# A change to a kernel

A Trainium2 kernel in raw Bass. Each change is traced through the code before it is run; then its result is given, and at the end why.

## The inputs

From the reference program:

~~~python
D_MODEL = 1024
BATCH = 1
SEQ = 512
DEPTH = 1
N_MEM = 256
GM_GROUPS = 4
GM_DIM = 128
GM_CHUNK = 128
GM_WIDTH = GM_GROUPS * GM_DIM
DN_HEADS = 4
DN_DK = 128
DN_DV = 128
DN_CHUNK = 64
CONV_W = 4
DN_QK = DN_HEADS * DN_DK
DN_V = DN_HEADS * DN_DV
MIX_WIDTH = GM_WIDTH + DN_V
D_FF = 4 * D_MODEL
XA_HEADS = 4
XA_DIM = D_MODEL // XA_HEADS
EPS = 1e-6
IN_SIZES = (GM_WIDTH, GM_WIDTH, DN_QK, DN_QK, DN_V, DN_V, DN_HEADS, DN_HEADS)
D_IN = 2 * GM_WIDTH + 2 * DN_QK + 2 * DN_V + 2 * DN_HEADS
CONV_WIDTH = D_MODEL
CONV_K = 3
HEAD_DIM = 64
N_Q_HEADS = 8
N_KV_HEADS = 2
GQA_GROUP = N_Q_HEADS // N_KV_HEADS
WINDOW = 128
BLOCK = WINDOW
ROPE_THETA = 10000.0
Q_WIDTH = N_Q_HEADS * HEAD_DIM
KV_WIDTH = N_KV_HEADS * HEAD_DIM
D_FF_2 = 2816
FFN_CONV_K = 3
EPS_2 = 1e-5
IN_SIZES_2 = (CONV_WIDTH, CONV_WIDTH, CONV_WIDTH, Q_WIDTH, KV_WIDTH, KV_WIDTH, D_MODEL, D_MODEL)
IN_WIDTH = sum(IN_SIZES_2)
IN_SPLITS = tuple(int(c) for c in np.cumsum(IN_SIZES_2)[:-1])
def setup_inputs(seed=0):
    out = dict(first_inputs(seed))
    for name, value in second_inputs(seed + 1).items():
        if name != "x":
            out[name + "_2"] = value
    return out
def setup_inputs(seed=0):
    import zlib
    import numpy as np
    out = dict(_drawn_inputs(seed))
    spreads = {}
    factors = {'gm_ln_g': 7.479,
     'gm_ln_b': 6.807,
     'gm_bs': 5.257,
     'dn_onorm': 5.26,
     'norm_xa': 8.0,
     'norm_mem': 8.0,
     'norm_mix_w_2': 2.923,
     'b_attn_out_2': 43.984,
     'sinks_2': 51.584,
     'norm_ffn_w_2': 13.571,
     'ffn_conv_b_2': 18.792,
     'norm_final_w_2': 8.255,
     'norm_ffn': 7.991,
     'b_in_2': 3.647}
    for name, (base, spread) in spreads.items():
        noise = np.random.default_rng([zlib.crc32(name.encode()), seed]).standard_normal(out[name].shape)
        drawn = base * np.exp(spread * noise) if base else spread * noise
        out[name] = __import__('jax').numpy.asarray(drawn.astype(out[name].dtype))
    for name, factor in factors.items():
        out[name] = (out[name] * factor).astype(out[name].dtype)
    return out
~~~

## The kernel

This version passes the check below. Parts that the changes do not touch are left out, as marked.

~~~python
from contextlib import ExitStack
import numpy as np
import concourse.bass as bass
from concourse import mybir
F32 = mybir.dt.float32
F32R = mybir.dt.float32r
I32 = mybir.dt.int32
ALU = mybir.AluOpType
ACT = mybir.ActivationFunctionType
AXIS_X = mybir.AxisListType.X
P = 128
D = 1024
KT = D // P
S = 512
NC = S // P
M = 256
MC = M // P
H = 4
XD = D // H
XT = XD // P
FF = 4 * D
FT = FF // P
F2T = 2816 // P
TAPS1, TAPS2 = 4, 3
PAD = TAPS1 - 1
EPS, EPS_2 = 1e-6, 1e-5
QH, KVH, HD = 8, 2, 64
QT = QH * HD // P
MASKED = -1e30
FFN_PARTS = [(k, min(k + KT, FT)) for k in range(0, FT, KT)]
FFN2_PARTS = [(k, min(k + KT, F2T)) for k in range(0, F2T, KT)]
SLOTS = 4
LEAD = SLOTS - 1
FRONT = 3
EARLY = 3
WARM = 11
BANKS = 4
A_INPUT, A_MEMORY, A_CROSS, A_FFN, A_SECOND, A_FFN2, A_FINAL, A_LAST = range(8)
B_MIX, B_CROSS, B_FFN, B_CONV, B_ATTN, B_MERGED, B_FFN2 = 0, 1, 2, 6, 7, 8, 9
HALVES = {"down2a": (A_FINAL, slice(0, S // 2)), "down2b": (A_LAST, slice(S // 2, S))}
HALF_OF = dict(HALVES.values())
KEPT = KT
ON_DVE = (A_INPUT, *HALF_OF)
def weight_order():
    out = []
    def add(name, n, k0=0, k1=KT):
        out.append((name, n, k0, k1))
# ... lines 48 to 59 left out
            add(name, n)
    for k0, k1 in FFN_PARTS:
        for n in range(k0, k1):
            add("ffn_w1", n)
        for n in range(KT):
            add("ffn_w2", n, k0, k1)
    for n in range(QT):
        add("q2", n)
    add("k2", 0)
    add("v2", 0)
    for n in range(KT):
        add("cc2", n)
        add("cx2", n)
        add("cb2", n)
    for n in range(KT):
        add("gc2", n)
        add("conv_out2", n)
    for n in range(KT):
        add("ga2", n)
        add("attn_out2", n, 0, QT)
    for n in range(KT):
        add("mix2", n)
# ... lines 82 to 89 left out
VALUE_BLOCKS = KT // 2
WEIGHTS = weight_order()
N_PROJ = len(WEIGHTS)
N_LOADS = N_PROJ - KEPT
FIRST_EXTRA = N_LOADS - (KEPT - SLOTS)
PROJ = {(name, n, k0): j for j, (name, n, k0, k1) in enumerate(WEIGHTS)}
COLUMNS = {}
# ... lines 97 to 104 left out
N_COLUMNS = sum(n for _, n in COLUMNS.values())
ROWS = {}
for _name, _n in (("gm_bs", H * P), ("a_log", H), ("dt_bias", H)):
    ROWS[_name] = (sum(n for _, n in ROWS.values()), _n)
N_ROWS = sum(n for _, n in ROWS.values())
LEVELS = P.bit_length() - 1
EYE, ONES, UPPER, BOUND, BAND = 0, 1, 2, 3, 4
HALF = P // 2
BLOCKS = [slice(r * HALF, (r + 1) * HALF) for r in range(2)]
LEVEL0 = 6
EYE_BLOCKS = LEVELS - 1
N_MATRICES = LEVEL0 + (EYE_BLOCKS + 2) // 2
def constant_matrices():
    j, i = np.indices((P, P))
    before = np.where(i > j, 0.0, MASKED)
    own = np.where(i <= j, 0.0, MASKED)
    out = [np.eye(P), np.ones((P, P)), j <= i, np.where(j <= i, 0.0, MASKED), before, own]
    j, i = j[:, :HALF] % HALF, i[:, :HALF]
    for level in range(LEVELS - 1):
        b = 1 << level
        out.append((i // (2 * b) == j // (2 * b)) & (i // b % 2 == 1) & (j // b % 2 == 0))
    out.append(i == j)
    out.append(np.zeros((P, N_MATRICES * P - sum(m.shape[1] for m in out))))
    return np.concatenate([np.asarray(m, np.float32) for m in out], axis=1)
PAIRS = [(n, g, pair) for n in range(NC) for pair in range(QT // 2) for g in range(KVH)]
PER_BLOCK = KVH * QT // 2
TURNED = QT + 1
def interleave(main, filler, main_steps, filler_steps):
    for i, _ in enumerate(main):
        if (i + 1) * filler_steps // main_steps > i * filler_steps // main_steps:
            next(filler, None)
    for _ in filler:
        pass
def schedule():
    out, done, split = [], set(), [0]
    def add(kind, n=0):
        out.append((kind, n))
    def split_ahead(j):
        while split[0] < min(j + LEAD + 1, N_LOADS) and (split[0] < SLOTS or split[0] - SLOTS in done or (
                split[0] >= FIRST_EXTRA and PROJ["gate2", F2T - 1, 0] in done)):
            add("split", split[0])
            split[0] += 1
    def project(name, n, k0=0, ka=None, kb=None):
        j = PROJ[name, n, k0]
        ka, kb = WEIGHTS[j][2] if ka is None else ka, WEIGHTS[j][3] if kb is None else kb
        if j < FRONT:
            done.add(j)
            return
        split_ahead(j)
        add("mm", (j, ka, kb))
        if kb == WEIGHTS[j][3]:
            done.add(j)
    def first_split(j):
        add("split", j)
        split[0] = j + 1
    aside, convolved, normed_heads = [], [], []
    def halves_and_aside(name, n):
        project(name, n, kb=KT // 2)
        while convolved:
            add("shape", convolved.pop(0))
        if aside:
            aside.pop(0)()
        yield
        project(name, n, ka=KT // 2)
        if aside:
            aside.pop(0)()
    def conv_qkv(n):
        yield from halves_and_aside("qkv", n)
        if n in (0, H):
            yield
        add("conv", n)
        convolved.append(n)
        yield
    def gates():
        project("logits", 0)
        yield
        add("logits")
        yield
        add("rates")
        yield
        add("decays")
        yield
        add("mix_bias")
        yield
    def scaled(h):
        add("norms", h)
        normed_heads.append(h)
# ... lines 192 to 217 left out
    def memory_norm():
        for t in range(KT):
            add("square", (A_MEMORY, t))
        yield
        add("root", A_MEMORY)
        yield
        add("row", A_MEMORY)
# ... lines 225 to 238 left out
    def recurrence():
        for c in range(NC):
            add("fresh", c)
            if c:
                yield
            add("state", c)
            yield
# ... lines 246 to 299 left out
    def beside_recurrence():
        yield from filler
        yield from memory_keys_and_values()
# ... lines 303 to 308 left out
    for _ in memory:
        pass
    def normed(g, t):
        add("stage", (g, t))
        add("square", (g, t))
    def begin_between(tiles, g):
        for (name, n), step in zip(tiles, ("root", "row")):
            project(name, n)
            add(step, g)
# ... lines 318 to 322 left out
    def attend_out(h):
        for d in range(XT):
            add("attend_out", h * XT + d)
            add("b", (B_CROSS, h * XT + d))
# ... lines 327 to 357 left out
    for p, (k0, k1) in enumerate(FFN_PARTS):
        if k1 == FT:
            add("tables")
        for n in range(k0, k1):
            if n >= 2:
                project("ffn_w1", n)
            add("relu", n)
            add("b", (B_FFN + p, n - k0))
        for n in range(KT):
            project("ffn_w2", n, k0)
            add("residual", (("ffn_w2", k0), n))
            if k1 == FT:
                normed(A_SECOND, n)
                add("square2", n)
    begin_between([("q2", n) for n in range(2)], A_SECOND)
    for n in range(TURNED):
        if n >= 2:
            project(*(("q2", n) if n < QT else ("k2", 0)))
        add("leave_q", n)
        if n:
            add("rotate", n - 1)
        if n < QT:
            add("normed", n)
    project("v2", 0)
    add("rotate", QT)
    add("value")
    for n in range(QT, KT):
        add("normed", n)
    def window_attention():
        for g in range(KVH):
            add("scores", g)
        yield
        for count in range(0, len(PAIRS), KVH):
            for g in range(KVH):
                if count + KVH + g < len(PAIRS):
                    add("scores", count + KVH + g)
            yield
            for g in range(KVH):
                add("turn_probs", count + g)
            yield
            if (count + KVH) % PER_BLOCK == 0:
                add("attended", count // PER_BLOCK)
                yield
    def conv_branch():
        for n in range(KT):
            project("cc2", n)
            add("cc", n)
            if n == 0:
                add("value_turn")
            yield
            project("cx2", n)
            add("cx", n)
            yield
            project("cb2", n)
            add("cb", n)
            add("b", (B_CONV, n))
            yield
        for n in range(KT):
            project("gc2", n)
            add("gate_c", n)
            yield
            project("conv_out2", n)
            add("conv_out", n)
            yield
    interleave(conv_branch(), window_attention(), 5 * KT, NC * (2 * QT // 2 + 1) + 1)
    for t in range(QT):
        add("b", (B_ATTN, t))
    for n in range(KT):
        project("ga2", n)
        add("gate_a", n)
        project("attn_out2", n)
# ... lines 429 to 468 left out
SCHEDULE = schedule()
PLACE = {}
# ... lines 471 to 473 left out
    def __init__(self, handle, kind, per):
        self.handle, self.before, self.total = handle, {}, 0
        for n in PLACE[kind]:
            self.before[n] = self.total, per(n)
            self.total += per(n)
    def at(self, n=0, i=None):
        base, count = self.before[n]
        i = count if i is None else i
        assert 1 <= i <= count
        return self, base + i
class Landing:
    def __init__(self, handle):
        self.handle = handle
    def at(self, times=1):
        return self, 16 * times
class Waits:
    def __init__(self, engine):
        self.engine, self.seen = engine, {}
    def wait_ge(self, signal, value):
        if value > self.seen.get(signal, 0):
            self.seen[signal] = value
            self.engine.wait_ge(signal.handle, value)
class Turns:
    def __init__(self, size, table):
        self.slot, self.before = {}, {}
        held, last, at = [None] * size, [None] * size, 0
        for kind, n in SCHEDULE:
# ... lines 501 to 511 left out
def temp_turns(kind, n):
# ... lines 513 to 538 left out
    if kind == "tables":
        return [("+", ("angle", 0)), ("+", ("turns", 0)), ("-", ("angle", 0)), ("-", ("turns", 0))]
    if kind == "relu":
        return [("+", ("relu", n))]
    if kind == "b" and B_FFN <= n[0] < B_CONV:
        return [("-", ("relu", (n[0] - B_FFN) * KT + n[1]))]
    if kind == "rotate":
        return [("+", ("other", n)), ("-", ("other", n))]
    if kind == "value":
        return [("+", ("value", 0))]
    if kind == "value_turn":
        return [("-", ("value", 0))]
    if kind == "cc":
        return [("+", ("cc", n))]
# ... lines 553 to 573 left out
def square_turns(kind, n):
    if kind == "square" and n[1]:
        return [("+", ("square", n)), ("-", ("square", n))]
    if kind == "square2" and n:
        return [("+", ("square2", n)), ("-", ("square2", n))]
    if kind == "shape" and n < 2 * H:
        return [("+", ("unit", n))]
    if kind == "sums":
        return [("-", ("unit", n)), ("-", ("unit", H + n))]
    if kind == "out_square":
        return [(act, ("out", h)) for h in (2 * n, 2 * n + 1) for act in "+-"]
    return []
# ... lines 586 to 596 left out
    if kind in ("row", "rates", "decays", "mix_bias", "sums", "mix", "decay", "turn", "out",
                "value_turn", "turn_probs", "attended"):
# ... lines 599 to 630 left out
TEMPS, SQUARES, SIDES = Turns(5, temp_turns), Turns(2, square_turns), Turns(4, side_turns)
def over_tokens(ap, n):
    return ap.unsqueeze(1).broadcast_to([ap.shape[0], n, ap.shape[1]])
def along(ap, n):
    return ap.unsqueeze(2).broadcast_to([ap.shape[0], ap.shape[1], n])
def chunked(ap):
    return ap.rearrange("p (c d) -> p c d", c=NC)
def heads(ap):
    return ap.rearrange("p (h d) -> p h d", h=H)
def chunk(c):
    return slice(c * P, (c + 1) * P)
def build_program(nc, x_in, mem_in, front_in, weights_in, ws_in, columns_in, rows_in, sinks_in, matrices_in,
                  positions_in, out):
    with ExitStack() as base:
        def sbuf(name, shape, dtype=F32, stack=None):
            return (stack or base).enter_context(nc.sbuf_tensor(name, shape, dtype))
        def semaphore(name):
            return base.enter_context(nc.semaphore(name))
        def signal(name, kind, per=1):
            return Signal(semaphore(name), kind, per if callable(per) else lambda n: per)
        def landing(name):
            return Landing(semaphore(name))
# ... lines 653 to 667 left out
        banks = [base.enter_context(nc.psum_tensor(f"bank{i}", [P, S], F32)) for i in range(8)]
# ... lines 669 to 713 left out
        rope_cos = sbuf("rope_cos", [P, S], stack=second)
        rope_sin = sbuf("rope_sin", [P, S], stack=second)
        q2 = sbuf("q2", [P, QT, S], stack=second)
        k2 = sbuf("k2", [P, S], stack=second)
# ... lines 718 to 733 left out
        def split_weights(j):
            if j < FIRST_EXTRA:
                return w_hi[:, j % SLOTS, :], w_lo[:, j % SLOTS, :]
            at = (j - FIRST_EXTRA) * 2
            return tuple(a[:, at:at + 2, :].rearrange("p t s -> p (t s)") for a in (a_hi, a_lo))
        def column(name, n=0):
            at, size = COLUMNS[name]
            assert n < size
            return columns[:, at + n:at + n + 1]
        def row(name, a=0, b=None):
            at, size = ROWS[name]
            return rows[:, at + a:at + (size if b is None else b)]
        def blocked(bank):
            return bank[:, 0:NC * HALF].rearrange("p (c d) -> p c d", c=NC)
        def by_head(ap):
            return ap.rearrange("p (h c) -> p h c", h=H)
        def by_chunk(ap):
            return ap.rearrange("p (h c) -> p c h", h=H)
        def temp(name, n=0):
            return wide[TEMPS.slot[name, n]][:, PAD:]
        def temp_wide(name, n=0):
            return wide[TEMPS.slot[name, n]]
        def square(name, n):
            return squares[SQUARES.slot[name, n]][:, :]
        def side(name, n=0):
            return banks[BANKS + SIDES.slot[name, n]][:, :]
        def root_of(g):
            return narrow[:, 14 if g == A_LAST else g, :]
        def norms(h):
            return (narrow[:, 7 + h, i * NC:(i + 1) * NC] for i in range(4))
        OUT_ROOT, ROOT_TWO, ROOT_BOTH = (narrow[:, i, :] for i in (11, 12, 13))
# ... lines 765 to 772 left out
        warm_ready = Landing(semaphore("warm_ready"))
# ... lines 774 to 809 left out
        zero_dve = Landing(semaphore("zero_dve"))
# ... lines 811 to 829 left out
        attend_turn_pe, attend_turn_act = signal("attend_turn_pe", "attend_turn", MC), signal("attend_turn_act", "attend_turn", MC)
        attend_out_pe = signal("attend_out_pe", "attend_out")
        gain_dve = signal("gain_dve", "tables")
        tables_dve, tables_act = signal("tables_dve", "tables", 18), signal("tables_act", "tables", 2)
        relu_dve, relu_act = signal("relu_dve", "relu"), signal("relu_act", "relu")
        leave_q_dve, leave_q_act = signal("leave_q_dve", "leave_q"), signal("leave_q_act", "leave_q")
        rotate_act, rotate_dve, rotate_pool = signal("rotate_act", "rotate"), signal("rotate_dve", "rotate"), signal("rotate_pool", "rotate", 2)
        normed_dve = signal("normed_dve", "normed")
        value_dve, value_act = signal("value_dve", "value"), signal("value_act", "value")
        value_turn_pe, value_turn_act = signal("value_turn_pe", "value_turn"), signal("value_turn_act", "value_turn")
        scores_pe, scores_dve, scores_act, scores_pool = (
            signal("scores_pe", "scores"), signal("scores_dve", "scores", 7), signal("scores_act", "scores", 3), signal("scores_pool", "scores"))
        turn_probs_pe, turn_probs_act = signal("turn_probs_pe", "turn_probs"), signal("turn_probs_act", "turn_probs")
# ... lines 843 to 853 left out
        def multiplied(name, n, k0=0):
            j = PROJ[name, n, k0]
            return mm_pe.at((j, mm_from[j], WEIGHTS[j][3]))
# ... lines 857 to 870 left out
        def full(name, n, k0=0):
            return banks[PROJ[name, n, k0] % BANKS][:, :]
        def value_bank(half, c):
            return banks[(PROJ["xa_wv", 0, 0] + 2 * half + c) % BANKS][:, :]
        RESIDUALS = ["w_out", "xa_wo", *(("ffn_w2", k0) for k0, _ in FFN_PARTS), "mix2", *(("down2", k0) for k0, _ in FFN2_PARTS[:-1])]
        BEFORE_STAGE = {A_CROSS: "w_out", A_FFN: "xa_wo", A_SECOND: ("ffn_w2", FFN_PARTS[-1][0]), A_FFN2: "mix2",
                        **{g: (name, FFN2_PARTS[-1][0]) for name, (g, _) in HALVES.items()}}
        def stage_source(g, t):
            if g == A_INPUT:
                return x0[:, t, :], column("norm_mix", t), x_tile_landed[t].at()
            if g == A_MEMORY:
                return mem_x[:, t, :], column("norm_mem", t), mem_landed.at()
            gain = {A_CROSS: column("norm_xa", t), A_FFN: column("norm_ffn", t), A_SECOND: gain12[:, t:t + 1],
                    A_FFN2: column("norm_ffn2", t), A_FINAL: column("norm_final2", t), A_LAST: column("norm_final2", t)}[g]
            return xs[:, t, HALF_OF.get(g, slice(0, S))], gain, residual_dve.at((BEFORE_STAGE[g], t))
        def a_free(g):
            return {A_MEMORY: ("gate", H - 1), A_CROSS: ("xa_wv", KT - 1), A_FFN: ("xa_wq", KT - 1),
                    A_SECOND: ("ffn_w1", FT - 1), A_FFN2: ("ga2", KT - 1)}[g]
# ... lines 889 to 902 left out
        def merged_slot(n):
            return (n + QT) % KT
        def b_slot(g, n):
            return merged_slot(n) if g == B_MERGED else n
# ... lines 907 to 920 left out
        OPERAND = {"qkv": A_INPUT, "logits": A_INPUT, "gu": A_INPUT, "gv": A_INPUT, "gate": A_INPUT, "xa_wk": A_MEMORY,
# ... lines 922 to 924 left out
        def b_generation(name, k0):
            if name in ("ffn_w2", "down2", *HALVES):
                return (B_FFN if name == "ffn_w2" else B_FFN2) + k0 // KT
            return {"w_out": B_MIX, "xa_wo": B_CROSS, "conv_out2": B_CONV, "attn_out2": B_ATTN, "mix2": B_MERGED}[name]
        def temp_free(name, n=0):
# ... lines 930 to 934 left out
                return b_dve.at((B_FFN + i // KT, i % KT))
            if what == "y":
                return b_dve.at((B_FFN2 + i // KT, i % KT))
            return {"buf": lambda: conv_dve.at(i), "acc": lambda: shape_act.at(i, 1), "logits": lambda: rates_pe.at(),
                    "v": lambda: statistics_pe.at(i), "normed": lambda: mix_dve.at(i), "cum": lambda: strict_pool.at(i),
                    "mem_sum": lambda: root_pe.at(A_MEMORY), "out": lambda: out_dve.at(i),
                    "angle": lambda: tables_dve.at(), "turns": lambda: tables_dve.at(), "other": lambda: rotate_pool.at(i),
                    "value": lambda: value_turn_pe.at(), "cc": lambda: cx_dve.at(i), "cx": lambda: b_dve.at((B_CONV, i)),
                    "cb": lambda: cb_dve.at(i), "gate_c": lambda: conv_out_dve.at(i), "gate_a": lambda: attn_out_dve.at(i),
                    "up": lambda: up_dve.at(i), "g": lambda: gated_dve.at(i)}[what]()
        def square_free(name, n):
            held = SQUARES.before[name, n]
            if held is None:
                return None
            what, i = held
            if what == "square":
                return square_dve.at(i) if i[0] in ON_DVE else square_pool.at(i)
            if what == "square2":
                return square2_pool.at(i)
            return sums_pe.at(i % H) if what == "unit" else out_square_pe.at(i // 2, i % 2 + 1)
# ... lines 955 to 972 left out
        def rstd_used(g):
            return {A_CROSS: lambda: gate_dve.at(H - 1), A_FFN: lambda: query_dve.at(KT - 1), A_SECOND: lambda: relu_dve.at(FT - 1),
                    A_FFN2: lambda: gate_a_dve.at(KT - 1)}[g]()
        SUM_BEFORE = {A_CROSS: A_INPUT, A_FFN: A_CROSS, A_SECOND: A_FFN, A_FFN2: A_SECOND, A_FINAL: A_FFN2, A_LAST: A_FFN2}
        def summed(g):
            return square_dve.at((g, KT - 1)) if g in ON_DVE else square_pool.at((g, KT - 1))
        def window(count):
            n, g, pair = PAIRS[count]
            halves = 1 if n == 0 else 2
            return n, g, pair, halves, P * halves, slice(g * HD, (g + 1) * HD)
        def tensor_program(pe):
            q = Waits(pe)
            def column_sums(to, what, last_signal):
                for c in range(to.shape[1]):
                    t = pe.matmul(to[:, c:c + 1], what[:, chunk(c)], ones[:, 0:1], start=True, stop=True)
                if last_signal is not None:
                    t.then_inc(last_signal.handle, 1)
            def spread(to, columns_of, last_signal):
                for c in range(to.shape[1] // P):
                    t = pe.matmul(to[:, chunk(c)], columns_of[:, c:c + 1].broadcast_to([P, P]), eye, start=True, stop=True)
                t.then_inc(last_signal.handle, 1)
            def wait_side(name, n=0):
                free = side_free(name, n)
                if free:
                    q.wait_ge(*free)
# ... lines 998 to 1000 left out
            for kind, n in SCHEDULE:
# ... lines 1002 to 1277 left out
                    q.wait_ge(*value_act.at())
                    wait_side("value_turn")
                    for c in range(NC):
                        t = pe.transpose(side("value_turn")[:, chunk(c)], temp("value")[:, chunk(c)], eye)
                    t.then_inc(value_turn_pe.handle, 1)
                elif kind == "scores" and n % KVH == 0:
                    q.wait_ge(*rotate_pool.at(QT))
                    for g in range(KVH):
                        wait_side("scores", n + g)
                    for i in range(2):
                        for count in range(n, n + KVH):
                            block, g, pair, halves, width, part = window(count)
                            b = side("scores", count)[:, 0:2 * width].rearrange("p (h k) -> p h k", h=2)
                            t = pe.matmul(b[:, i, :], q2[part, 2 * pair + i, chunk(block)], k2[part, (block + 1) * P - width:(block + 1) * P],
                                          start=True, stop=True)
                            if i == 1:
                                t.then_inc(scores_pe.handle, 1)
                elif kind == "turn_probs":
                    block, g, pair, halves, width, part = window(n)
                    s = scores2[n % (2 * KVH)][:, 0:2 * width].rearrange("p (h k) -> p h k", h=2)
                    b = side("turn_probs", n)[:, 0:2 * width].rearrange("p (a h q) -> p a h q", a=halves, h=2)
# ... lines 1299 to 1316 left out
        def scalar_program(act):
# ... lines 1318 to 1323 left out
            for kind, n in SCHEDULE:
# ... lines 1325 to 1366 left out
                elif kind == "square2":
                    q.wait_ge(*residual_dve.at((BEFORE_STAGE[A_SECOND], n)))
                    if n:
                        free = square_free("square2", n)
# ... lines 1371 to 1495 left out
                elif kind == "tables":
                    free = temp_free("angle")
                    if free:
                        q.wait_ge(*free)
                    act.dma_start(temp("angle").bitcast(I32), positions_in.partition_broadcast(P)).then_inc(pos_landed.handle, 16)
                    for i, to in enumerate((rope_sin, rope_cos)):
                        q.wait_ge(*tables_dve.at(0, 10 + 8 * i))
                        act.activation(to[:, :], to[:, :], ACT.Sin).then_inc(tables_act.handle, 1)
                elif kind == "relu":
                    q.wait_ge(*relu_dve.at(n))
                    act.activation(temp("relu", n), temp("relu", n), ACT.Square).then_inc(relu_act.handle, 1)
                elif kind == "leave_q":
                    to = q2[:, n, :] if n < QT else k2[:, :]
                    q.wait_ge(*leave_q_dve.at(n))
                    act.activation(to, to, ACT.Identity, bias=column("b_q", n) if n < QT else column("b_k")).then_inc(leave_q_act.handle, 1)
                elif kind == "rotate":
                    to, other = q2[:, n, :] if n < QT else k2[:, :], temp("other", n)
# ... lines 1513 to 1516 left out
                    for at in range(0, P, HD):
                        low, high = slice(at, at + HD // 2), slice(at + HD // 2, at + HD)
                        act.activation(other[low, :], to[high, :], ACT.Copy, scale=-1.0)
                        t = act.activation(other[high, :], to[low, :], ACT.Copy)
                    t.then_inc(rotate_act.handle, 1)
                elif kind == "value":
                    q.wait_ge(*value_dve.at())
# ... lines 1524 to 1536 left out
                    act.activation(sink, sink, ACT.Exp).then_inc(scores_act.handle, 1)
                elif kind == "turn_probs":
                    block, g, pair, halves, width, part = window(n)
                    q.wait_ge(*turn_probs_pe.at(n))
                    if n >= PER_BLOCK:
                        q.wait_ge(*attended_pe.at(n // PER_BLOCK - 1))
                    q.wait_ge(*normed_dve.at(KT - 1))
                    act.activation(probs2_t[g][:, 0:halves, 2 * pair:2 * pair + 2, :],
                                   side("turn_probs", n)[:, 0:2 * width].rearrange("p (a h q) -> p a h q", a=halves, h=2),
                                   ACT.Copy).then_inc(turn_probs_act.handle, 1)
                elif kind == "cx":
                    q.wait_ge(*cx_dve.at(n, 1))
                    act.activation(temp("cx", n), temp("cx", n), ACT.Identity, bias=column("b_cx", n)).then_inc(cx_act.handle, 1)
# ... lines 1550 to 1567 left out
        def vector_program(dve):
# ... lines 1569 to 1572 left out
            def wait_temp(name, n=0):
                free = temp_free(name, n)
                if free:
                    q.wait_ge(*free)
            def leave(to, name, n, k0=0, scale=rstd, width=S):
                q.wait_ge(*multiplied(name, n, k0))
                if scale is rstd:
                    g = OPERAND[name]
                    q.wait_ge(*row_act.at(g, 1))
                else:
                    q.wait_ge(*row_act.at(A_MEMORY))
                return dve.tensor_tensor(to, full(name, n, k0)[0:to.shape[0], 0:width], scale[0:to.shape[0], 0:width], ALU.mult)
            def taps(acc, buf, count, weight, done, n, first):
                for i in range(count - 1):
                    q.wait_ge(*done.at(n, first + i))
                    at = PAD - (count - 1) + i
                    dve.scalar_tensor_tensor(acc, buf[:, at:at + S], weight(i), acc, ALU.mult, ALU.add).then_inc(done.handle, 1)
            q.wait_ge(*columns_landed.at())
            for kind, n in SCHEDULE:
# ... lines 1592 to 1699 left out
                elif kind == "normalise":
                    mean_var, bank, normed = ln_mean[n % 2], side("statistics", n), temp("normed", n)
                    wait_temp("normed", n)
                    q.wait_ge(*statistics_pool.at(n))
                    for c in range(NC):
# ... lines 1705 to 1707 left out
                elif kind == "mix":
# ... lines 1709 to 1714 left out
                    q.wait_ge(*mix_dve.at(n, 1))
                    dve.tensor_tensor(y_a[:, n, :], y_a[:, n, :], normed, ALU.mult).then_inc(mix_dve.handle, 1)
                elif kind == "gate":
                    leave(gate[:, n, :], "gate", n).then_inc(gate_dve.handle, 1)
# ... lines 1719 to 1821 left out
                elif kind == "residual":
# ... lines 1823 to 1829 left out
                    elif what == ("down2", 0) or what == "mix2":
                        q.wait_ge(*(normed_dve.at(t) if what == "mix2" else residual_dve.at(("mix2", t))))
                    else:
                        q.wait_ge(*residual_dve.at((RESIDUALS[RESIDUALS.index(what) - 1], t)))
# ... lines 1834 to 1854 left out
                elif kind == "tables":
# ... lines 1856 to 1861 left out
                    limit = float(np.nextafter(np.float32(np.pi), np.float32(0)))
                    wait_temp("turns")
                    q.wait_ge(*pos_landed.at())
                    dve.tensor_copy(turns, angle.bitcast(I32)).then_inc(tables_dve.handle, 1)
                    q.wait_ge(*tables_dve.at(0, 1))
                    dve.tensor_scalar(angle, turns, column("inv_freq"), None, ALU.mult).then_inc(tables_dve.handle, 1)
                    q.wait_ge(*root_pe.at(A_FFN))
                    at = 2
                    for to, quarter in ((rope_sin, 0.0), (rope_cos, 0.25)):
                        q.wait_ge(*tables_dve.at(0, at))
                        dve.tensor_scalar(turns, angle, float(1 / (2 * np.pi)), quarter, ALU.mult, ALU.add).then_inc(tables_dve.handle, 1)
                        q.wait_ge(*tables_dve.at(0, at + 1))
                        dve.tensor_scalar(turns, turns, magic, None, ALU.add).then_inc(tables_dve.handle, 1)
                        q.wait_ge(*tables_dve.at(0, at + 2))
                        dve.tensor_scalar(turns, turns, magic, None, ALU.subtract).then_inc(tables_dve.handle, 1)
                        q.wait_ge(*tables_dve.at(0, at + 3))
                        dve.scalar_tensor_tensor(to[:, :], turns, -two_pi[0], angle, ALU.mult, ALU.add).then_inc(tables_dve.handle, 1)
                        for i, part in enumerate(two_pi[1:]):
                            q.wait_ge(*tables_dve.at(0, at + 4 + i))
                            dve.scalar_tensor_tensor(to[:, :], turns, -part, to[:, :], ALU.mult, ALU.add).then_inc(tables_dve.handle, 1)
                        q.wait_ge(*tables_dve.at(0, at + 6))
                        dve.tensor_scalar(to[:, :], to[:, :], float(quarter * 2 * np.pi), limit, ALU.add, ALU.min).then_inc(tables_dve.handle, 1)
                        q.wait_ge(*tables_dve.at(0, at + 7))
                        dve.tensor_scalar(to[:, :], to[:, :], -limit, None, ALU.max).then_inc(tables_dve.handle, 1)
                        at += 8
                elif kind == "relu":
# ... lines 1888 to 1890 left out
                    dve.scalar_tensor_tensor(temp("relu", n), full("ffn_w1", n), 0.0, rstd[:, :], ALU.max, ALU.mult).then_inc(relu_dve.handle, 1)
                elif kind == "leave_q":
                    if n < QT:
                        leave(q2[:, n, :], "q2", n).then_inc(leave_q_dve.handle, 1)
                    else:
                        leave(k2[:, :], "k2", 0).then_inc(leave_q_dve.handle, 1)
                elif kind == "rotate":
                    other = temp("other", n)
                    q.wait_ge(*rotate_act.at(n))
                    q.wait_ge(*tables_act.at())
                    dve.tensor_tensor(other, other, rope_sin[:, :], ALU.mult).then_inc(rotate_dve.handle, 1)
                elif kind == "normed":
                    q.wait_ge(*row_act.at(A_SECOND, 2))
                    q.wait_ge(*stage_act.at((A_SECOND, n)))
                    q.wait_ge(*square_act.at((A_SECOND, n)))
                    q.wait_ge(*square2_act.at(n))
                    dve.scalar_tensor_tensor(xs[:, n, :], xs[:, n, :], column("norm_final", n), rstd1[:, :], ALU.mult, ALU.mult
                                             ).then_inc(normed_dve.handle, 1)
                elif kind == "value":
                    wait_temp("value")
                    leave(temp("value"), "v2", 0).then_inc(value_dve.handle, 1)
                elif kind == "scores":
                    block, g, pair, halves, width, part = window(n)
                    s = scores2[n % (2 * KVH)][:, 0:2 * width].rearrange("p (h k) -> p h k", h=2)
                    b = side("scores", n)[:, 0:2 * width].rearrange("p (h k) -> p h k", h=2)
                    biggest, bias, total, sink, inverse = (soft2[n % (2 * KVH)][:, i, :] for i in range(5))
                    own_sinks = sinks[:, g * QT + 2 * pair:g * QT + 2 * pair + 2]
                    q.wait_ge(*scores_pe.at(n))
                    if n >= 2 * KVH:
                        q.wait_ge(*turn_probs_pe.at(n - 2 * KVH))
                        q.wait_ge(*scores_pool.at(n - 2 * KVH))
                    q.wait_ge(*normed_dve.at(KT - 1))
                    dve.scalar_tensor_tensor(s, b, HD ** -0.5, over_tokens(band[:, 2 * P - width:2 * P], 2), ALU.mult, ALU.add
                                             ).then_inc(scores_dve.handle, 1)
                    q.wait_ge(*scores_dve.at(n, 1))
                    dve.reduce_max(biggest, s, AXIS_X).then_inc(scores_dve.handle, 1)
                    q.wait_ge(*scores_dve.at(n, 2))
                    dve.tensor_tensor(biggest, biggest, own_sinks, ALU.max).then_inc(scores_dve.handle, 1)
# ... lines 1929 to 1936 left out
                elif kind == "attended":
                    q.wait_ge(*attended_pe.at(n))
                    dve.tensor_copy(q2[:, :, chunk(n)], side("attended", n).rearrange("p (h q) -> p h q", h=QT)).then_inc(attended_dve.handle, 1)
                elif kind == "cc":
                    wait_temp("cc", n)
# ... lines 1942 to 1962 left out
                elif kind == "conv_out":
                    q.wait_ge(*multiplied("conv_out2", n))
                    q.wait_ge(*gate_c_act.at(n))
                    q.wait_ge(*normed_dve.at(KT - 1))
                    dve.tensor_tensor(merged[:, n, :], full("conv_out2", n), temp("gate_c", n), ALU.mult).then_inc(conv_out_dve.handle, 1)
                elif kind == "gate_a":
# ... lines 1969 to 1999 left out
        def pool_program(pool):
            q = Waits(pool)
            def power(ap, signal_of):
                q.wait_ge(*first_matrices_landed.at())
                pool.tensor_tensor(ap, ap, column("minus_half").broadcast_to([P, ap.shape[1]]), ALU.pow).then_inc(signal_of.handle, 1)
            q.wait_ge(*columns_landed.at())
            for kind, n in SCHEDULE:
                if kind == "square" and n[1] and n[0] not in ON_DVE:
# ... lines 2008 to 2010 left out
                    q.wait_ge(*(square_act.at((g, 0)) if t == 1 else square_pool.at((g, t - 1))))
                    pool.tensor_tensor(total, total, square("square", n)[:, 0:total.shape[1]], ALU.add).then_inc(square_pool.handle, 1)
                elif kind == "logits":
                    q.wait_ge(*consts_landed.at(4))
                    pool.affine_select(out=ws[:, :, :], in_=ws[:, :, :], pattern=[[0, H], [1, P]], compare_op=ALU.is_ge, fill=0.0,
                                       base=0, channel_multiplier=-1).then_inc(ws_pool.handle, 1)
                elif kind == "square2" and n:
                    q.wait_ge(*square2_act.at(n))
                    q.wait_ge(*(square2_act.at(0) if n == 1 else square2_pool.at(n - 1)))
                    pool.tensor_tensor(square_sum2[:, :], square_sum2[:, :], square("square2", n), ALU.add).then_inc(square2_pool.handle, 1)
                elif kind == "root":
                    one = root_of(n)[:, 0:MC if n in (A_MEMORY, *HALF_OF) else NC]
                    q.wait_ge(*root_dve.at(n, 1))
                    power(one, root_pool)
                    if n == A_SECOND:
                        q.wait_ge(*root_dve.at(n, 4))
                        power(ROOT_TWO[:, 0:NC], root_pool)
                        q.wait_ge(*root_pool.at(n, 2))
                        pool.tensor_tensor(ROOT_BOTH[:, 0:NC], one, ROOT_TWO[:, 0:NC], ALU.mult).then_inc(root_pool.handle, 1)
                elif kind == "sums":
                    q_square, k_square, k_inverse, k_norm = norms(n)
                    q.wait_ge(*sums_dve.at(n))
                    q.wait_ge(*first_matrices_landed.at())
                    pool.tensor_tensor(k_inverse, k_square, column("minus_half").broadcast_to([P, NC]), ALU.pow).then_inc(sums_pool.handle, 1)
                elif kind == "statistics":
                    q.wait_ge(*statistics_dve.at(n))
                    power(ln_mean[n % 2][:, :, 1], statistics_pool)
                elif kind == "strict":
# ... lines 2039 to 2044 left out
                    q.wait_ge(*strict_pe.at(n))
                    pool.tensor_tensor(qh, qh, chunked(temp("cum", n)), ALU.mult).then_inc(strict_pool.handle, 1)
                elif kind == "level_y" and n[1] < LEVELS - 2:
                    h, level = n
                    if level == 1:
                        q.wait_ge(*strict_dve.at(h, 6))
                    else:
                        q.wait_ge(*level_y_pe.at((h, level - 1), 1))
                    pool.tensor_tensor(level_b[h % 2][(level + 1) % 2][:, :, :], strict_b[h % 2][:, :, :],
                                       over_tokens(half_matrix(level + 1), NC), ALU.mult).then_inc(level_y_pool.handle, 1)
                elif kind == "state" and n < NC - 2:
                    q.wait_ge(*state_dve.at(n))
                    pool.tensor_tensor(memory_d[:, :, :], memory_s[:, :, :], along(by_head(TOTAL_EXP)[:, :, n + 1], P), ALU.mult
                                       ).then_inc(state_pool.handle, 1)
                elif kind == "out_root":
                    q.wait_ge(*out_root_dve.at())
                    power(OUT_ROOT, out_root_pool)
                elif kind == "b" and n[0] == B_MIX and n[1] < H:
                    g, i = n
                    q.wait_ge(*b_act.at(n))
                    pool.tensor_tensor(b_lo[:, i, :], y_a[:, i, :], b_hi[:, i, :].bitcast(F32), ALU.subtract).then_inc(b_pool.handle, 1)
                elif kind == "rotate":
                    to = q2[:, n, :] if n < QT else k2[:, :]
                    q.wait_ge(*rotate_act.at(n))
                    q.wait_ge(*tables_act.at())
                    pool.tensor_tensor(to, to, rope_cos[:, :], ALU.mult).then_inc(rotate_pool.handle, 1)
                    q.wait_ge(*rotate_dve.at(n))
                    q.wait_ge(*rotate_pool.at(n, 1))
                    pool.tensor_tensor(to, to, temp("other", n), ALU.add).then_inc(rotate_pool.handle, 1)
                elif kind == "scores":
                    block, g, pair, halves, width, part = window(n)
                    s = scores2[n % (2 * KVH)][:, 0:2 * width].rearrange("p (h k) -> p h k", h=2)
                    q.wait_ge(*scores_dve.at(n))
                    pool.tensor_tensor(s, s, along(soft2[n % (2 * KVH)][:, 4, :], width), ALU.mult).then_inc(scores_pool.handle, 1)
        def sync_program(sp):
            q = Waits(sp)
            def load_weights(j):
                size = (WEIGHTS[j][3] - WEIGHTS[j][2]) * P
                sp.dma_start(raw[:, j % SLOTS, 0:size], weights_in[j - FRONT, :, 0:size]).then_inc(raw_landed[j % SLOTS].handle, 16)
# ... lines 2084 to 2116 left out
def tiled(w):
    k, n = w.shape
    return w.reshape(k // P, P, n // P, P).transpose(2, 0, 1, 3)
def value_blocks(w):
    halves = w.reshape(VALUE_BLOCKS, 2, P, 2, S).transpose(3, 0, 1, 2, 4)
    return halves.reshape(KT, 2, P, VALUE_BLOCKS, P).transpose(0, 1, 3, 2, 4).reshape(KT, KT, P, P)
def paired_heads(w, axis):
    shape = list(w.shape)
    parts = shape[:axis] + [KVH, QT, HD] + shape[axis + 1:]
    return np.swapaxes(w.reshape(parts), axis, axis + 1).reshape(shape)
def kernel(**inputs):
# ... lines 2128 to 2133 left out
    at = np.cumsum([0, D, D, D, QH * HD, KVH * HD, KVH * HD, D, D])
# ... lines 2135 to 2142 left out
        "q2": tiled(paired_heads(q, 1)), "k2": tiled(k), "v2": tiled(v), "gc2": tiled(gc), "ga2": tiled(ga),
# ... lines 2144 to 2150 left out
    def cols(vector):
        return vector.reshape(-1, P).T
    taps = lambda w: np.concatenate([cols(w[i]) for i in range(w.shape[0])], axis=1)
    inv_freq = (10000.0 ** (-np.arange(0, HD, 2, dtype=np.float32) / HD)).astype(np.float32)
    constant = {"inv_freq": np.tile(inv_freq, P // len(inv_freq))[:, None],
# ... lines 2156 to 2183 left out
    args = [nc.dram_tensor(name, v.shape, mybir.dt.from_np(v.dtype), kind="ExternalInput").ap()
            for name, v in arrays.items()]
    out = nc.dram_tensor("out", (KT, P, S), F32, kind="ExternalOutput").ap()
# ... lines 2187 to 2190 left out
~~~

## The check

Each version is built for the chip and then run in the instruction-level simulator with its race detector on. The run must end, and the outputs must be finite and agree with the reference within bounds. A version can fail by a data race, a semaphore race, a deadlock, NaN or inf, wrong values, a read of memory that it has not written, or a refusal by the build. The simulator fills memory that was never written with NaN and refuses most reads of bytes that still belong to an earlier tile.

## Change 1, to the kernel above

~~~diff
--- before.py
+++ after.py
@@ -63,9 +63,9 @@
             add("ffn_w1", n)
         for n in range(KT):
             add("ffn_w2", n, k0, k1)
+    add("k2", 0)
     for n in range(QT):
         add("q2", n)
-    add("k2", 0)
     add("v2", 0)
     for n in range(KT):
         add("cc2", n)
@@ -369,20 +369,21 @@
             if k1 == FT:
                 normed(A_SECOND, n)
                 add("square2", n)
-    begin_between([("q2", n) for n in range(2)], A_SECOND)
-    for n in range(TURNED):
-        if n >= 2:
-            project(*(("q2", n) if n < QT else ("k2", 0)))
+    begin_between([("k2", 0), ("q2", 0)], A_SECOND)
+    turned = [QT, *range(QT)]
+    for i, n in enumerate(turned):
+        if i >= 2:
+            project("q2", n)
         add("leave_q", n)
-        if n:
-            add("rotate", n - 1)
-        if n < QT:
-            add("normed", n)
+        if i:
+            add("rotate", turned[i - 1])
+        if i >= 2:
+            add("turned", turned[i - 2])
+    add("rotate", turned[-1])
+    add("turned", turned[-2])
     project("v2", 0)
-    add("rotate", QT)
     add("value")
-    for n in range(QT, KT):
-        add("normed", n)
+    add("turned", turned[-1])
     def window_attention():
         for g in range(KVH):
             add("scores", g)
@@ -410,6 +411,7 @@
             yield
             project("cb2", n)
             add("cb", n)
+            add("normed", n)
             add("b", (B_CONV, n))
             yield
         for n in range(KT):
@@ -543,7 +545,9 @@
     if kind == "b" and B_FFN <= n[0] < B_CONV:
         return [("-", ("relu", (n[0] - B_FFN) * KT + n[1]))]
     if kind == "rotate":
-        return [("+", ("other", n)), ("-", ("other", n))]
+        return [("+", ("other", n))]
+    if kind == "turned":
+        return [("-", ("other", n))]
     if kind == "value":
         return [("+", ("value", 0))]
     if kind == "value_turn":
@@ -833,7 +837,7 @@
         tables_dve, tables_act = signal("tables_dve", "tables", 18), signal("tables_act", "tables", 2)
         relu_dve, relu_act = signal("relu_dve", "relu"), signal("relu_act", "relu")
         leave_q_dve, leave_q_act = signal("leave_q_dve", "leave_q"), signal("leave_q_act", "leave_q")
-        rotate_act, rotate_dve, rotate_pool = signal("rotate_act", "rotate"), signal("rotate_dve", "rotate"), signal("rotate_pool", "rotate", 2)
+        rotate_act, rotate_dve, turned_dve = signal("rotate_act", "rotate"), signal("rotate_dve", "turned"), signal("turned_dve", "turned", 2)
         normed_dve = signal("normed_dve", "normed")
         value_dve, value_act = signal("value_dve", "value"), signal("value_act", "value")
         value_turn_pe, value_turn_act = signal("value_turn_pe", "value_turn"), signal("value_turn_act", "value_turn")
@@ -938,7 +942,7 @@
             return {"buf": lambda: conv_dve.at(i), "acc": lambda: shape_act.at(i, 1), "logits": lambda: rates_pe.at(),
                     "v": lambda: statistics_pe.at(i), "normed": lambda: mix_dve.at(i), "cum": lambda: strict_pool.at(i),
                     "mem_sum": lambda: root_pe.at(A_MEMORY), "out": lambda: out_dve.at(i),
-                    "angle": lambda: tables_dve.at(), "turns": lambda: tables_dve.at(), "other": lambda: rotate_pool.at(i),
+                    "angle": lambda: tables_dve.at(), "turns": lambda: tables_dve.at(), "other": lambda: turned_dve.at(i),
                     "value": lambda: value_turn_pe.at(), "cc": lambda: cx_dve.at(i), "cx": lambda: b_dve.at((B_CONV, i)),
                     "cb": lambda: cb_dve.at(i), "gate_c": lambda: conv_out_dve.at(i), "gate_a": lambda: attn_out_dve.at(i),
                     "up": lambda: up_dve.at(i), "g": lambda: gated_dve.at(i)}[what]()
@@ -1281,7 +1285,8 @@
                         t = pe.transpose(side("value_turn")[:, chunk(c)], temp("value")[:, chunk(c)], eye)
                     t.then_inc(value_turn_pe.handle, 1)
                 elif kind == "scores" and n % KVH == 0:
-                    q.wait_ge(*rotate_pool.at(QT))
+                    q.wait_ge(*turned_dve.at(QT))
+                    q.wait_ge(*turned_dve.at(2 * window(n)[2] + 1))
                     for g in range(KVH):
                         wait_side("scores", n + g)
                     for i in range(2):
@@ -1540,7 +1545,6 @@
                     q.wait_ge(*turn_probs_pe.at(n))
                     if n >= PER_BLOCK:
                         q.wait_ge(*attended_pe.at(n // PER_BLOCK - 1))
-                    q.wait_ge(*normed_dve.at(KT - 1))
                     act.activation(probs2_t[g][:, 0:halves, 2 * pair:2 * pair + 2, :],
                                    side("turn_probs", n)[:, 0:2 * width].rearrange("p (a h q) -> p a h q", a=halves, h=2),
                                    ACT.Copy).then_inc(turn_probs_act.handle, 1)
@@ -1894,11 +1898,15 @@
                         leave(q2[:, n, :], "q2", n).then_inc(leave_q_dve.handle, 1)
                     else:
                         leave(k2[:, :], "k2", 0).then_inc(leave_q_dve.handle, 1)
-                elif kind == "rotate":
-                    other = temp("other", n)
+                elif kind == "turned":
+                    other, to = temp("other", n), q2[:, n, :] if n < QT else k2[:, :]
                     q.wait_ge(*rotate_act.at(n))
                     q.wait_ge(*tables_act.at())
                     dve.tensor_tensor(other, other, rope_sin[:, :], ALU.mult).then_inc(rotate_dve.handle, 1)
+                    dve.tensor_tensor(to, to, rope_cos[:, :], ALU.mult).then_inc(turned_dve.handle, 1)
+                    q.wait_ge(*rotate_dve.at(n))
+                    q.wait_ge(*turned_dve.at(n, 1))
+                    dve.tensor_tensor(to, to, other, ALU.add).then_inc(turned_dve.handle, 1)
                 elif kind == "normed":
                     q.wait_ge(*row_act.at(A_SECOND, 2))
                     q.wait_ge(*stage_act.at((A_SECOND, n)))
@@ -2063,14 +2071,6 @@
                     g, i = n
                     q.wait_ge(*b_act.at(n))
                     pool.tensor_tensor(b_lo[:, i, :], y_a[:, i, :], b_hi[:, i, :].bitcast(F32), ALU.subtract).then_inc(b_pool.handle, 1)
-                elif kind == "rotate":
-                    to = q2[:, n, :] if n < QT else k2[:, :]
-                    q.wait_ge(*rotate_act.at(n))
-                    q.wait_ge(*tables_act.at())
-                    pool.tensor_tensor(to, to, rope_cos[:, :], ALU.mult).then_inc(rotate_pool.handle, 1)
-                    q.wait_ge(*rotate_dve.at(n))
-                    q.wait_ge(*rotate_pool.at(n, 1))
-                    pool.tensor_tensor(to, to, temp("other", n), ALU.add).then_inc(rotate_pool.handle, 1)
                 elif kind == "scores":
                     block, g, pair, halves, width, part = window(n)
                     s = scores2[n % (2 * KVH)][:, 0:2 * width].rearrange("p (h k) -> p h k", h=2)
~~~

### Trace

1. The diff, hunk by hunk.
- `weight_order`: `k2` moves ahead of the four `q2` tiles in `WEIGHTS`, so the `PROJ` indices, the weight slots and `full` banks (mod `BANKS` = 4) of those five tiles shift.
- `schedule`, begin part: order `turned = [4, 0, 1, 2, 3]`; a new step kind `turned`; the eight `normed` steps leave this region.
- `conv_branch`: `add("normed", n)` now stands between `cb` n and `b (B_CONV, n)`.
- `temp_turns`: temp `other` is taken at `rotate` and released at `turned`.
- Signals: `rotate_dve` counts over `turned`; `turned_dve` (2 per step) is new; `rotate_pool` is gone.
- `temp_free`: `other` frees on `turned_dve.at(i)`.
- Tensor `scores`: waits on `turned_dve` instead of `rotate_pool`.
- Scalar `turn_probs`: the wait on `normed_dve.at(KT - 1)` is removed.
- Vector: a `turned` branch does both multiplications and the add on `q2`/`k2`.
- Pool: the `rotate` branch is removed.

2. Weight order against projection order. `begin_between([("k2", 0), ("q2", 0)], A_SECOND)` projects k2, then q2 0. The loop over `turned` then projects q2 1, 2, 3 at i = 2, 3, 4, and `v2` follows. That is the sequence of `weight_order`, so the prefetch in `split_ahead` walks upward without a skip. `multiplied` and `full` both go through `PROJ[name, n, k0]`, so the banks move with the names.

3. Expansion of the `turned` loop:
- i=0: `leave_q` 4.
- i=1: `leave_q` 0, `rotate` 4.
- i=2: project q2 1, `leave_q` 1, `rotate` 0, `turned` 4.
- i=4: project q2 3, `leave_q` 3, `rotate` 2, `turned` 1.
- Tail: `rotate` 3, `turned` 2, project v2, `value`, `turned` 3.

Every `turned` n follows its `rotate` n. Is the temp table of five slots overrun? At most two `other` temps are held together (3 and 2), then `value` joins `other` 3, so two again. Slots suffice as far as the printed lines show; part of `temp_turns` is left out.

4. The values of `turned_dve`. `Signal` accumulates in `PLACE` order, which is schedule order: 4, 0, 1, 2, 3. So `at(4)` = 2, `at(0)` = 4, `at(1)` = 6, `at(2)` = 8, `at(3)` = 10. `rotate_dve` for `turned` 4 is 1 and for 3 is 5. In the vector branch the first multiplication increments `rotate_dve`, the second increments `turned_dve` to base + 1, and both are waited for (`rotate_dve.at(n)`, `turned_dve.at(n, 1)`) before the add. That matters because the Trainium skill's Vector engine page says that its drain does not make a same-engine read after write safe. The waits supply what is needed.

5. Does the in-place cosine write collide with ScalarE reading `to` for the half swap? `q.wait_ge(*rotate_act.at(n))` stands ahead of both multiplications, and `rotate_act` is attached to the last ScalarE copy of that step. `q.wait_ge(*tables_act.at())` covers `rope_cos` and `rope_sin`. All operands are fp32 SBUF tiles starting at partition 0, legal for VectorE.

6. Does TensorE see finished q2 tiles? `scores` n reads `q2[part, 2 * pair + i]` for i = 0, 1. For n = 0, `pair` = 0, and the wait is `turned_dve.at(1)` = 6, which covers tiles 0 and 1 and k2. For pair 1 it is `at(3)` = 10, which covers tiles 2 and 3. `PAIRS` puts both groups of a pair next to each other, so `window(n)[2]` for even n holds for n + 1 as well. The reads are covered.

7. Who still waits on `normed_dve`, now that its steps moved? The printed waits:
- vector `scores`: `q.wait_ge(*normed_dve.at(KT - 1))`, ahead of the `scalar_tensor_tensor` into `s`; the diff has no hunk there;
- vector `conv_out`: the same wait;
- vector `residual` for `mix2`: `normed_dve.at(t)`;
- scalar `turn_probs`: removed.

`normed_dve` has one increment per step, in order 0 to 7, so `at(KT - 1)` = 8. All eight increments come from `dve.scalar_tensor_tensor(xs[:, n, :], ...)` in the vector program itself.

8. Where do the `normed` steps fall relative to `scores`? `interleave(conv_branch(), window_attention(), 5 * KT, NC * (2 * QT // 2 + 1) + 1)` has 40 main steps and 4 * 5 + 1 = 21 filler steps. A filler step runs where (i + 1) * 21 // 40 rises.
- i=0 (`cc2` 0, `cc` 0, `value_turn`): 21 // 40 = 0, no filler.
- i=1 (`cx2` 0, `cx` 0): 42 // 40 = 1, the first filler step adds `scores` 0 and `scores` 1.
- i=2 (`cb2` 0, `cb` 0, `normed` 0, `b`): 63 // 40 = 1, none.
- i=3: 84 // 40 = 2, the second filler step adds `scores` 2 and 3.
- i=23 (`cb2` 7): `normed` 7 is added, when i has already given 23 * 21 // 40 = 12 filler steps.

So `scores` 0 is in `SCHEDULE` ahead of `normed` 0, and far ahead of `normed` 7.

9. Does the vector program walk that list in order? Yes: `for kind, n in SCHEDULE:`, and its `scores` branch has no condition on n. At `scores` 0 the first wait, `scores_pe.at(0)`, can be met by TensorE (step 6). Then comes a wait for `normed_dve` ≥ 8.

Could `Waits.seen` drop that wait? It drops only a value already waited for on this engine. The printed vector waits on this signal at steps earlier in the schedule are none: `conv_out` and `residual` of `mix2` come later. Even a left-out earlier wait for 8 would itself block.

Could another engine raise the signal? The printed increment is only in the vector `normed` branch. At that point zero `normed` steps have been issued, so the count is 0. VectorE waits for 8 increments that stand behind the wait in its own instruction stream. The Trainium skill describes each engine as having one instruction stream and program counter of its own, so nothing behind the wait can be reached. This never clears, whatever the timing.

10. What stops with it? VectorE stands at `scores` 0. `cb` 0, `normed` 0 and all later vector work are never issued. ScalarE and GpSimd wait on `scores_dve`, and TensorE eventually waits for operands that the stopped engines have to write. The output stores never follow.

11. Remaining places. With the scalar `turn_probs` wait gone, is `probs2_t` written too early? Those writes need `turn_probs_pe`, which needs the softmax of `scores`, and vector `scores` still carries the wait; so that line orders them, though none is reached. The buffer allocations around `probs2_t` are partly left out. The moved `normed` in-place writes keep their waits on `row_act`, `stage_act`, `square_act` and `square2_act`, all of earlier steps. Whether a left-out line still names `rotate_pool` cannot be seen and carries no weight here.

12. Weighing. Nothing in steps 2 to 6 yields a fault: the rotation on VectorE is ordered and its counts agree. Steps 7 to 9 give a fault that is certain on every schedule: VectorE waits in `scores` 0 for `normed_dve` = 8 while all eight increments lie later in its own program. No race or wrong value on the printed lines precedes it. The forecast is a deadlock.

Verdict before the run: it deadlocks (chance of passing: 3 in 100).

### Result

The version deadlocked.

~~~text
DeadlockException: Deadlock detected!
simulate(): machine quiescent with 39 timeline(s) still parked — deadlock:
  core 0 I-10699: parked on SemWait { wait: SyncWait { sync_type: semaphore, id: 232, ant_name: Some("scores_dve"), wait_mode: sem_ge_imm, wait_value: Some(4), wait_reg: None }, receive_overhead_ns: 8 }
  core 0 I-12955: parked on SemWait { wait: SyncWait { sync_type: semaphore, id: 226, ant_name: Some("normed_dve"), wait_mode: sem_ge_imm, wait_value: Some(8), wait_reg: None }, receive_overhead_ns: 7 }
[cut]
~~~

## Trying a fix

Step 9 found it: VectorE's `scores` 0 waits for `normed_dve` 8, the second parked line; `scores_dve` 4, the first, is ScalarE's likely wait. All eight `normed` steps must precede `scores` 0. Moving them keeps the buffer ordering that deleting the wait could lose.

~~~diff
--- before.py
+++ after.py
@@ -409,8 +409,10 @@
             project("cx2", n)
             add("cx", n)
+            if n == 0:
+                for t in range(KT):
+                    add("normed", t)
             yield
             project("cb2", n)
             add("cb", n)
-            add("normed", n)
             add("b", (B_CONV, n))
             yield
~~~

The eight `normed` steps stay in `conv_branch`, after the rotation, and now precede the first filler step, so VectorE issues all eight increments before its wait in `scores` 0. Signal totals and interleave counts stay the same. `turn_probs` remains ordered through `scores`, and the `conv_out` and `mix2` waits come later. The remaining risk is a fault in the moved rotation or a left-out line that the deadlock hid; it looks small. Chance of passing: 90 in 100.

The patched version passed the check.

The run confirms that the `scores` 0 wait can now be met and that the rotation hunks hold in the simulator; the patched version was not run on a chip. The patch cures the fault but gives up the spread of `normed` beside the later convolution tiles, likely more order than needed. "must precede" holds only while the wait stays; its line in vector `scores` was the other place. The buffer ordering is a guess at left-out lines.

## Why change 1 failed

The deciding rule comes from the code: one engine's program runs in `SCHEDULE` order, so a wait that only the same program's later instructions can meet never clears. The architecture page agrees that each engine has its own instruction stream and program counter. Before the change, all `normed` steps preceded the first `scores`, so the same line was always met. A chip would hang too (not run).

The trace in hindsight. Steps 8 and 9 decided it, and their arithmetic holds on a recount: 42 // 40 = 1 at i = 1, 63 // 40 = 1 at i = 2, and 23 * 21 // 40 = 12.

Step 7 lists the printed waits, as it says; lines are left out, so other waits could not be excluded. Step 1 overstates one shift: `k2` moves by four places, and with `SLOTS` and `BANKS` both 4 its weight slot and its bank stay as they were. Among those five tiles only the four `q2` tiles change theirs.

The temp count in step 3 and the `probs2_t` order in step 11 rested partly on left-out lines. The pass of the patched version shows that the temp slots sufficed. It keeps the vector wait, so it agrees with the order that step 11 took from it, but it does not show whether the `probs2_t` writes need that order. The trace named no second fault.

To carry over. When steps move later in a schedule that every engine walks in order, find each wait on their signal and check that its increments can still be reached. Where the waiting engine makes them itself, they must stand ahead of the wait in its own program. Where another engine makes them, that engine must be able to reach them without anything that comes after the wait.
